# A change to a kernel

A Trainium2 kernel in raw Bass. Each change is traced through the code before it is run; then its result is given, and at the end why.

## The inputs

From the reference program:

~~~python
D_MODEL = 1024
BATCH = 1
SEQ = 256
DEPTH = 2
N_MIXERS = 2
N_MLSTM = (DEPTH + 1) // 2
N_HGRN = DEPTH // 2
CHUNK = 64
M_HEADS = 8
M_DV = D_MODEL // M_HEADS
M_DQK = M_DV // 2
M_QK = M_HEADS * M_DQK
M_V = M_HEADS * M_DV
M_PROJ = 2 * M_QK + 2 * M_V + 2 * M_HEADS
CONV_K = 4
IGATE_CAP = 15.0
HG_EXPAND = 128
HG_HEADS = D_MODEL // HG_EXPAND
HG_DK = HG_EXPAND
HG_DV = D_MODEL // HG_HEADS
HG_PROJ = 2 * HG_HEADS * HG_DK + 2 * D_MODEL
D_FF = 2816
N_EXPERTS = 8
TOP_K = 2
D_FF_EXPERT = D_FF // 2
EPS = 1e-6
NEG = -1e30
F_FLOOR = 1e-30
DEPTH_2 = 1
MEM_LEN = 256
MOBA_HEADS = 8
MOBA_HEAD_DIM = 64
MOBA_BLOCK = 256
MOBA_TOPK = 3
FOX_HEADS = 8
FOX_HEAD_DIM = 64
MEM_HEADS = 4
MEM_HEAD_DIM = 128
Q_BLOCK = 128
ROPE_THETA = 500000.0
ROPE_FRACTION_DIV = 4
N_BRANCHES = 3
D_FF_2 = ((-((-8 * D_MODEL) // 3)) + 255) // 256 * 256
NORM_EPS = 1e-6
MOBA_WIDTH = MOBA_HEADS * MOBA_HEAD_DIM
FOX_WIDTH = FOX_HEADS * FOX_HEAD_DIM
MEM_WIDTH = MEM_HEADS * MEM_HEAD_DIM
def setup_inputs(seed=0):
    out = dict(first_inputs(seed))
    for name, value in second_inputs(seed + 1).items():
        if name != "x":
            out[name + "_2"] = value
    return out
def setup_inputs(seed=0):
    import zlib
    import numpy as np
    out = dict(_drawn_inputs(seed))
    spreads = {}
    factors = {'norm1_w': 3.685,
     'norm2_w': 2.859,
     'm_i_bias': 8.0,
     'm_conv_b': 8.0,
     'm_norm_w': 6.537,
     'h_norm_w': 4.588,
     'g_q_moba_2': 4.199,
     'g_k_moba_2': 5.651,
     'g_q_fox_2': 4.697,
     'g_k_fox_2': 4.615,
     'g_q_mem_2': 8.0,
     'g_k_mem_2': 8.0,
     'g_mem_2': 5.847,
     'b_forget_2': 32.272}
    for name, (base, spread) in spreads.items():
        noise = np.random.default_rng([zlib.crc32(name.encode()), seed]).standard_normal(out[name].shape)
        drawn = base * np.exp(spread * noise) if base else spread * noise
        out[name] = jnp.asarray(drawn.astype(out[name].dtype))
    for name, factor in factors.items():
        out[name] = (out[name] * factor).astype(out[name].dtype)
    return out
~~~

## The kernel

This version passes the check below. Parts that the changes do not touch are left out, as marked.

~~~python
from contextlib import ExitStack
import numpy as np
import concourse.bass as bass
from concourse import mybir
SEQ, D = 256, 1024
KT = D // 128
TT = SEQ // 128
M_HEADS, M_DQK, M_DV = 8, 64, 128
M_QK, M_V = M_HEADS * M_DQK, M_HEADS * M_DV
H_HEADS, H_D = 8, 128
D_FF, N_EXPERTS = 2816, 8
D_GROUP = D_FF // 2
# ... lines 13 to 18 left out
N_RAW, N_HL = 3, 3
N_RAW_E = 6
UNIT = 2048
# ... lines 22 to 32 left out
PAIR_HEADS = 2 + 2 + 1 + 2 + 2 + 1 + 2 + 1
PAIR_FFN = PAIR_HEADS + 2 + 1 + 2 + 2
# ... lines 35 to 54 left out
ATT_UNITS = (gate_units(0) + gate_units(1) + gate_units(2)
# ... lines 56 to 59 left out
assert len(ATT_UNITS_IN) == N_PAIRS + 1 and len(ATT_UNITS) == ATT_INSIDE + 6
def att_bank(u):
    return 6 if u < ATT_INSIDE else (0, 2, 6)[(u - ATT_INSIDE) % 3]
FEATURE_TPS = (2, 4, 6, 8, 10, 12, 14, 22, 24)
QK_TPS = FEATURE_TPS[-2] - 7
FEATURE_PAIRS = (3, PAIR_HEADS + 1, PAIR_FFN - 1, PAIR_LEVELS - 1,
# ... lines 66 to 75 stand in the diff
    return 4 + h % 2
def t_bank_s(gh):
    return 2 * (gh % 2)
# ... lines 79 to 90 left out
assert len(H_ADA) == len(FFN_ADA) == 8
# ... lines 92 to 121 left out
def build(nc, t, out):
    fp, fr, bf, i32 = mybir.dt.float32, mybir.dt.float32r, mybir.dt.bfloat16, mybir.dt.int32
    ALU, ACT, AX = mybir.AluOpType, mybir.ActivationFunctionType, mybir.AxisListType
    ctx = ExitStack()
    with ctx:
# ... lines 127 to 129 left out
        def sem(name):
            return ctx.enter_context(nc.semaphore(name))
        raw = sb("raw", [128, N_RAW, UNIT])
        whi = sb("whi", [128, N_HL, UNIT], fr)
        wlo = sb("wlo", [128, N_HL, UNIT], fr)
        X = sb("X", [128, TT, D])
        AH = sb("AH", [128, KT, SEQ], fr)
        AL = sb("AL", [128, KT, SEQ], fr)
        HH = sb("HH", [128, 12, SEQ], fr)
        HL = sb("HL", [128, 12, SEQ], fr)
        acc = sb("acc", [128, 3, UNIT])
        GB = sb("GB", [128, 2, D])
# ... lines 142 to 146 left out
        adab = sb("adab", [128, 96])
        mod = sb("mod", [128, 4, KT])
        cond = sb("cond", [128, KT])
        wsm = sb("wsm", [128, KT, 88])
# ... lines 151 to 153 left out
        with ExitStack() as plain:
            AF = plain.enter_context(nc.sbuf_tensor("AF", [128, KT, SEQ], fp))
            TS = plain.enter_context(nc.sbuf_tensor("TS", [128, TT, D], fp))
            Z = plain.enter_context(nc.sbuf_tensor("Z", [128, 10240], fp))
        t_high = sb("t_high", [128, TT, D], fr)
        t_low = sb("t_low", [128, TT, D], fr)
# ... lines 160 to 162 left out
        ps = ctx.enter_context(nc.psum_tensor("ps", [128, 8, 512], fp))
# ... lines 164 to 179 left out
        gate_cur = col[:, 296:300].rearrange("p (i x) -> p i x", i=TT)
        crowd_f = col[:, 300:301]
        ms, nt = col[:, 240:256], col[:, 256:272]
# ... lines 183 to 189 stand in the diff
        rows_in, small_in, cst_in, x_in, late_in = (sem("rows_in"), sem("small_in"), sem("cst_in"), sem("x_in"),
                                                    sem("late_in"))
        vec_step, act_step = sem("vec_step"), sem("act_step")
        c_in, c_tp, late_small = sem("c_in"), sem("c_tp"), sem("late_small")
        cleared, ones_set, consts_set = sem("cleared"), sem("ones_set"), sem("consts_set")
        rows_t, vec_set, cond_set = sem("rows_t"), sem("vec_set"), sem("cond_set")
# ... lines 196 to 203 left out
        m_sc, m_exp, m_pt, m_o, heads_done = (sem("m_sc"), sem("m_exp"), sem("m_pt"), sem("m_o"), sem("heads_done"))
        h_act, h_vec, f_set, u_free = sem("h_act"), sem("h_vec"), sem("f_set"), sem("u_free")
# ... lines 206 to 212 stand in the diff
        pick_set, place_tp, place_set = sem("pick_set"), sem("place_tp"), sem("place_set")
        e_gather, e_high, e_in = sem("e_gather"), sem("e_high"), sem("e_in")
# ... lines 215 to 226 left out
        qk = Z[:, 0:2048].rearrange("p (k t) -> p k t", k=KT)
# ... lines 228 to 238 left out
        hq, hk, hb = acc[:, 0, :], acc[:, 1, :], acc[:, 2, :]
# ... lines 240 to 250 left out
        e_hid = acc[:, 1, :].rearrange("p (b j n) -> p b j n", b=2, j=TT)
# ... lines 252 to 255 left out
        raw_at = [raw[:, i, :] for i in range(N_RAW)] + [acc[:, 0, :], acc[:, 2, :], Z[:, 2048:4096]]
# ... lines 257 to 260 left out
        memx = tok(acc[:, 0, :])
# ... lines 262 to 278 left out
        class Walk:
# ... lines 280 to 285 left out
            def next_raw(self):
                s = self.slot
                self.slot = (s + 1) % self.depth
                self.uses[s] = self.uses[s] + 1
                return s, self.uses[s] * 16
# ... lines 291 to 298 left out
            def after_groups(self, n, pairs=8):
# ... lines 300 to 304 left out
                w.free_at = {(w.slot + k) % w.depth: (w_lo, w.unit - w.depth + k + 1) for k in range(w.depth)}
# ... lines 306 to 308 left out
        JOBS = [KT * COLS[j // 2][1] for j in range(12)] + [512 * KS[j % 3][1] for j in range(6)]
# ... lines 310 to 317 left out
        def _(sp):
            w = Walk()
            def load(w, src, n, view):
                slot, _ = w.next_raw()
                if slot in w.free_at:
                    s, v = w.free_at[slot]
                    sp.wait_ge(s, v)
                sp.dma_start(view(raw_at[slot][:, 0:n]), src).then_inc(raw_full[slot], 16)
                return slot
            def t_unit(w, wm, c0, n):
                slot = load(w, wm[:, 0:KT, c0:c0 + n], KT * n, lambda r: r.rearrange("p (k n) -> p k n", k=KT))
                u, _ = w.next_unit()
                w.free_at[slot] = (w_lo, u + 1)
            def m_unit(w, wm, k0, nk, c0, n=512):
                slot = load(w, wm[:, k0:k0 + nk, c0:c0 + n], nk * n, lambda r: r.rearrange("p (k n) -> p k n", k=nk))
                u, _ = w.next_unit()
                w.free_at[slot] = (w_lo, u + 1)
            def ada_unit(w, layer, chunk, k):
                slot = load(w, ada_w[layer][k, :, chunk * UNIT:(chunk + 1) * UNIT], UNIT, lambda r: r)
                w.ada += 1
                w.free_at[slot] = (ada_used, w.ada)
            def ada_two(w, layer, c0, m):
                src = ada_w[layer][2 * m:2 * m + 2, :, c0:c0 + D].rearrange("k p n -> p k n")
                slot = load(w, src, UNIT, lambda r: r.rearrange("p (k n) -> p k n", k=2))
                w.ada += 1
                w.free_at[slot] = (ada_used, w.ada)
            def m_matrix(w, wm, c0, chunks, kts=KT):
                for c in range(chunks):
                    for k0 in range(0, kts, 4):
                        m_unit(w, wm, k0, 4, c0 + 512 * c)
            def group(w, wg, wu, wd, side=lambda j: None):
# ... lines 349 to 353 left out
                for c in range(2):
                    for n, (k0, nk) in enumerate(KS):
                        m_unit(w, wd, k0, nk, 512 * c)
                        side(12 + 3 * c + n)
            def expert(w, e, j0, j1, later=0):
# ... lines 359 to 363 left out
                for wm, k0, nk, c0, n in units[j0:j1]:
                    m_unit(w, wm, k0, nk, c0, n)
            def half(w, names, e, side=lambda j: None):
                g, u, d = (t[n][0] for n in names)
                cut = slice(e * D_GROUP, (e + 1) * D_GROUP) if isinstance(e, int) else bass.ds(e * D_GROUP, D_GROUP)
# ... lines 369 to 374 stand in the diff
            taken = 0
# ... lines 376 to 388 stand in the diff
                if e == 0 and j in GATE_ADA:
                    ada_two(w, 0, 5 * D, GATE_ADA.index(j))
# ... lines 391 to 393 left out
            units += [lambda m=m: m_unit(w, h_in, 4 * (m % 2), 4, 2 * D + 512 * (m // 2)) for m in range(8)]
            units += [lambda m=m: m_unit(w, h_out, 4 * (m // 2), 4, 512 * (m % 2)) for m in range(4)]
            for u, unit in enumerate(units):
                unit()
                if u in H_ADA:
                    ada_unit(w, 1, 2, H_ADA.index(u))
            w.depth = N_RAW_E
            assert w.slot == 0
            expert(w, 0, 0, N_RAW)
            sp.wait_ge(heads_done, 2)
            expert(w, 0, N_RAW, N_RAW_E)
            with sp.Fori(0, N_EXPERTS - 1) as e:
                v = w.after_groups(e)
                sp.compute_val(e * (D * D_GROUP) * 4)
# ... lines 408 to 411 left out
            w.depth = N_RAW
            for k0 in (0, 4):
                m_unit(w, w_mkv, k0, 4, 0)
            sp.wait_ge(*w.free_at[N_RAW])
            sp.dma_start(memx, t["mem_2"][0].rearrange("(i p) n -> p i n", p=128)).then_inc(mem_in, 16)
            for k0 in (0, 4):
                m_unit(w, w_mkv, k0, 4, 512)
            for blk in QKV_ORDER:
                m_matrix(w, w_in2, Q_MEM if blk == 6 else 512 * blk, 1)
            for kind, b, c, k0 in ATT_UNITS:
                if kind == "g":
                    m_unit(w, w_in2, k0, 4, A_COL + D * b + 512 * c)
                else:
                    m_unit(w, w_br[b], 0, 4, 512 * c)
# ... lines 426 to 430 left out
            sp.dma_start(out_rows[:, :, 0:512], X[:, :, 0:512]).then_inc(out_done, 16)
            for i in range(TT):
                sp.wait_ge(out_ready, i + 2)
                sp.dma_start(out_rows[:, i, 512:D], X[:, i, 512:D]).then_inc(out_done, 16)
# ... lines 435 to 443 left out
        def _(act):
# ... lines 445 to 452 left out
            act.dma_start(X[:, :, :], t["x"][0].rearrange("(i p) n -> p i n", p=128)).then_inc(x_in, 16)
# ... lines 454 to 463 left out
            act.activation(cond[:, :], ps[:, 3, 0:8], ACT.Silu).then_inc(cond_set, 1)
            def hi(w, n=UNIT):
                s, full = w.next_raw()
                u, h = w.next_unit()
                act.wait_ge(raw_full[s], full)
                at_least(act, w_used, u - N_HL + 1)
                act.activation(whi[:, h, 0:n], raw_at[s][:, 0:n], ACT.Copy).then_inc(w_hi, 1)
# ... lines 471 to 473 left out
            def skip_raw(w, n):
                for _ in range(n):
                    w.next_raw()
# ... lines 477 to 482 left out
            def second_half(scale, shift=None, split=True):
# ... lines 484 to 497 left out
                ins.then_inc(half_set, 1)
# ... lines 499 to 644 left out
            act.wait_ge(mod_set, 1)
            second_half(scl, mod[:, 0, :])
            for g in range(2):
                act.dma_start(GB[:, g, :], t["ada_b"][0:1, D * (2 + 3 * g):D * (3 + 3 * g)].to_broadcast([128, D]))\
# ... lines 649 to 662 left out
            def values_out(c):
                act.wait_ge(w_used, 6 + 2 * c)
                bank = 2 * ((PAIR_HEADS - 6 + 2 * c) % 4)
# ... lines 666 to 670 left out
                act.sem_inc(ps_free, 1)
# ... lines 672 to 674 left out
            def output_gate(c):
# ... lines 676 to 678 left out
                act.sem_inc(ps_free, 1)
# ... lines 680 to 689 left out
            for slot in range(M_HEADS + 1):
# ... lines 691 to 702 left out
                take(M_SLOTS[slot])
                if slot >= 3:
                    squares_of(slot - 3)
            squares_of(M_HEADS - 2)
            features_high(vec[:, V_MNORM:V_MNORM + 8], (0,))
# ... lines 708 to 713 stand in the diff
                    skip_raw(w, 1)
            def skip_first(j):
                skip_ada(j)
                if j in GATE_ADA:
                    skip_raw(w, 1)
            for j in range(LEAD):
                hi(w)
                skip_first(j)
# ... lines 722 to 727 stand in the diff
            late = [(wsm[:, :, 40:48], wview(t["moe_router"][0]))]
            late += [(wsm[:, :, c0:c0 + 8], w_in2[:, :, F_LOGIT:F_LOGIT + 8]) for c0 in (48, 80)]
# ... lines 730 to 749 left out
            second_half(scl, mod[:, 0, :])
            act.dma_start(GB[:, 1, :], t["ada_b"][1:2, 5 * D:6 * D].to_broadcast([128, D])).then_inc(late_gate, 16)
            h_first = w.unit - LEAD
            def h_hi(u):
                hi(w)
                if u in H_ADA:
                    skip_raw(w, 1)
# ... lines 757 to 760 left out
            def forget_out(c):
                src = h_unit_pair(2 * c)
                cut = slice(1024 * c, 1024 * c + 1024)
                if c == 0:
                    act.wait_ge(l_mm, H_STEPS.index((0, "c")) + 1)
# ... lines 766 to 787 left out
            def level_out(c, s):
                n, masked = H_STEPS.index((c, s)), H_STEPS.index((c, 5))
# ... lines 790 to 865 left out
            act.dma_start(fwb, t["final_norm_w"].rearrange("(o n) -> o n", o=1).to_broadcast([128, D])).then_inc(late_in, 16)
# ... lines 867 to 901 left out
            def block_out(j):
# ... lines 903 to 905 left out
                act.sem_inc(ps_free, 1)
            def transposed_out(n):
# ... lines 908 to 913 left out
                act.sem_inc(ps_free, 1)
# ... lines 915 to 953 left out
            def gate(u):
# ... lines 955 to 959 left out
                act.sem_inc(ps_free, 1)
# ... lines 961 to 980 left out
        def _(pe):
            w = Walk()
            stage = [0]
            def pair(w):
                p, bank = w.next_pair()
                at_least(pe, ps_free, p - 3)
                return bank
# ... lines 988 to 1010 left out
            def m_unit(w, bank, k0, nk, kts, sh=AH, sl=AL, s0=0, n=512, tiles=TT, t0=0, between=lambda: None,
                       by_tile=False):
                u, h = w.next_unit()
                if sh is AH:
                    input_half(k0 // 4)
                pe.wait_ge(w_lo, u + 1)
                wh = whi[:, h, 0:nk * n].rearrange("p (k n) -> p k n", k=nk)
                wl = wlo[:, h, 0:nk * n].rearrange("p (k n) -> p k n", k=nk)
                for i in range(tiles):
                    for k in range(nk):
                        kk = k0 + k
                        cut = slice(128 * (t0 + i), 128 * (t0 + i + 1))
                        ins = three(ps[:, bank + i, 0:n], sh[:, s0 + kk, cut], sl[:, s0 + kk, cut], wh[:, k, :], wl[:, k, :],
                                    kk == 0, kk == kts - 1)
                    if i == 0:
                        between()
                        if by_tile:
                            ins.then_inc(tile_used, 1)
                ins.then_inc(w_used, 1)
# ... lines 1030 to 1034 left out
            def keep_busy(w, n, bank=None):
                if bank is None:
                    at_least(pe, ps_free, w.pair - 3)
                    bank = 2 * w.pb
                for _ in range(n):
                    pe.matmul(ps[:, bank, 0:SEQ], ident, ones[:, :], start=True, stop=True)
            def transposes(w, before=0):
                stage[0] += 1
                keep_busy(w, before)
                for q in range(2):
                    pe.wait_ge(ts_ready, 2 * stage[0] - 1 + q)
                    bank = pair(w)
                    for k in range(4):
                        for i in range(TT):
                            ins = pe.transpose(ps[:, bank + k // 2, SEQ * (k % 2) + 128 * i:SEQ * (k % 2) + 128 * (i + 1)],
                                               TS[:, i, 512 * q + 128 * k:512 * q + 128 * (k + 1)], ident)
                    ins.then_inc(tp_done, 1)
# ... lines 1052 to 1090 left out
            def expert(w, e, tiles):
# ... lines 1092 to 1133 left out
                for k0, nk in KS:
# ... lines 1135 to 1137 left out
                    m_unit(w, bank, k0, nk, FT, HH, HL, tiles=tiles)
                put_back(pair(w), 1)
            def two_experts(w, e):
# ... lines 1141 to 1159 left out
                for x in range(2):
# ... lines 1161 to 1163 left out
                    for c, (_, n) in enumerate(E_COLS):
                        gu_bank = pair(w)
                        for up in range(2):
                            for k0 in (0, 4):
                                if x == 0 and c == 0 and not up:
                                    pe.wait_ge(e_in, 2 * e + k0 // 4 + 1)
                                m_unit(w, gu_bank + up, k0, 4, KT, n=n, tiles=1, t0=x)
# ... lines 1171 to 1183 left out
                    for k0, nk in KS:
                        pe.wait_ge(e_hidden, 6 * e + 3 * x + 1 + k0 // 4)
                        m_unit(w, bank, k0, nk, FT, HH, HL, tiles=1, t0=x)
# ... lines 1187 to 1189 left out
                    for k0, nk in KS:
# ... lines 1191 to 1194 left out
                        m_unit(w, bank, k0, nk, FT, HH, HL, tiles=1, t0=x)
                gather(w, TT, (1,))
                put_back(pair(w), 1, 1)
            pe.wait_ge(cst_in, 16)
            pe.wait_ge(c_in, 16)
            bank = pair(w)
# ... lines 1201 to 1219 stand in the diff
            bank = pair(w)
            t_unit(w, bank)
            pe.wait_ge(small_in, 4 * 16)
            for k in range(KT):
                ins = pe.matmul(ps[0:40, gate_bank, 0:SEQ], wsm[:, k, 0:40], AF[:, k, :], start=k == 0, stop=k == KT - 1)
# ... lines 1225 to 1262 left out
            def m_gate_half(n):
                c, k0, i = n // 4, 4 * (n // 2 % 2), n % 2
                if i == 0:
                    if k0 == 0:
                        p, _ = w.next_pair()
                        if c:
                            pe.wait_ge(ps_free, p)
# ... lines 1270 to 1275 left out
                for k in range(4):
                    kk = k0 + k
                    ins = three(ps[:, 6 + i, :], AH[:, kk, 128 * i:128 * (i + 1)], AL[:, kk, 128 * i:128 * (i + 1)],
                                wh[:, k, :], wl[:, k, :], kk == 0, kk == KT - 1)
# ... lines 1280 to 1285 left out
            for slot in range(M_HEADS + 1):
# ... lines 1287 to 1292 left out
                if slot == M_HEADS - 1:
                    p, _ = w.next_pair()
                    pe.wait_ge(ps_free, p)
                    pe.wait_ge(ada_used, 16)
                    ada_rows(6, acc[:, 1, :], 0).then_inc(ada_sum, 1)
                if slot >= 1:
                    m_values(slot - 1)
# ... lines 1300 to 1307 stand in the diff
                    for i in range(TT):
                        ins = pe.transpose(ps[:, bank + k // 2, SEQ * (k % 2) + 128 * i:SEQ * (k % 2) + 128 * (i + 1)],
                                           TS[:, i, 512 * q + 128 * k:512 * q + 128 * (k + 1)], ident)
# ... lines 1311 to 1316 stand in the diff
            second_bank = pair(w)
# ... lines 1318 to 1329 stand in the diff
            def second_gate():
                pe.wait_ge(ada_used, 29)
                ada_rows(pair(w), acc[:, 2, :], 1024).then_inc(ada_sum, 1)
            group(w, second_gate)
            pe.wait_ge(ada_used, 32)
            ada_cols(pair(w), 0, acc[:, 0, :], 0, 16).then_inc(ada_sum, 1)
            group(w)
            transposes(w, 16)
            keep_busy(w, 4)
            new_input()
            assert w.pair == PAIR_LEVELS
            group_of = [a.rearrange("p (g t) -> p g t", g=16) for a in (hk, hq)]
            def level_product(c, s):
                n = H_STEPS.index((c, s))
# ... lines 1344 to 1348 left out
                else:
                    pe.wait_ge(l_kq, H_UPDATES.index((c, s)) + 1)
# ... lines 1351 to 1358 left out
            def value_product(c):
                n, last = H_STEPS.index((c, "o")), H_STEPS.index((c, 8))
# ... lines 1361 to 1372 left out
            def normed_transposes(c):
                n = H_STEPS.index((c, "t"))
# ... lines 1375 to 1382 left out
            def gate_sums(c):
                n = H_STEPS.index((c, "g"))
                pe.wait_ge(l_free[n % 2], n // 2)
                pe.wait_ge(ada_used, 40 + 8 * c)
                sums, n0 = ((acc[:, 1, :], 0), (late_sums, 1024))[c]
                ada_rows(h_step_bank(n), sums, n0).then_inc(l_mm, 1)
            def column_sums(c):
                n = H_STEPS.index((c, "c"))
                pe.wait_ge(l_free[n % 2], n // 2)
                pe.wait_ge(ada_used, 40 + 8 * c)
                sums, n0 = ((acc[:, 1, :], 1024), (late_sums, 0))[c]
                ada_cols(h_step_bank(n), 0, sums, n0, 8).then_inc(l_mm, 1)
# ... lines 1395 to 1406 left out
            for u in range(16):
                j = u // 2
                if u % 2 == 0:
                    pe.wait_ge(ps_free, PAIR_LEVELS - 3 + min(j, 1))
# ... lines 1411 to 1415 left out
                if u == 0:
                    pe.wait_ge(ps_free, PAIR_LEVELS)
# ... lines 1418 to 1500 left out
            pe.wait_ge(ps_free, w.pair)
# ... lines 1502 to 1559 left out
            def stream_half(u, i):
                kind, b, c, k0 = ATT_UNITS[u]
                if i == 0:
                    if kind == "b":
                        pe.wait_ge(t_y, 4 * b + 4)
                    if k0 == 0:
                        p, _ = w.next_pair()
                        pe.wait_ge(ps_free, p if u < ATT_INSIDE else p - 2)
# ... lines 1568 to 1599 left out
            pe.wait_ge(ps_free, w.pair)
# ... lines 1601 to 1620 left out
        def _(dve):
            steps = [0]
            def link_count(n):
                dve.sem_inc(vec_step, n)
# ... lines 1625 to 1628 left out
            def both(ins, s, n):
                ins.then_inc(s, 1)
                dve.wait_ge(s, n)
            def free(w, ins):
                w.next_pair()
                ins.then_inc(ps_free, 1)
                dve.wait_ge(ps_free, w.pair)
            def bank_of(w):
                return 2 * w.pb
# ... lines 1638 to 1646 left out
            def ada_unit(w, sums, k):
                s, full = w.next_raw()
                at_least(dve, ada_used, w.ada)
                dve.wait_ge(raw_full[s], full)
                if k == 0:
                    ins = dve.tensor_scalar(sums, raw_at[s], cond[:, 0:1], None, ALU.mult)
                else:
                    ins = dve.scalar_tensor_tensor(sums, raw_at[s], cond[:, k:k + 1], sums, ALU.mult, ALU.add)
                ins.then_inc(ada_used, 1)
                w.ada += 1
            def ada_two(w, sums, m):
                s, full = w.next_raw()
                at_least(dve, ada_used, w.ada)
                dve.wait_ge(raw_full[s], full)
                two = raw_at[s].rearrange("p (k n) -> p k n", k=2)
                if m == 0:
                    link(dve.tensor_scalar(sums, two[:, 0, :], cond[:, 0:1], None, ALU.mult))
                else:
                    link(dve.scalar_tensor_tensor(sums, two[:, 0, :], cond[:, 2 * m:2 * m + 1], sums, ALU.mult, ALU.add))
                dve.scalar_tensor_tensor(sums, two[:, 1, :], cond[:, 2 * m + 1:2 * m + 2], sums, ALU.mult, ALU.add)\
                   .then_inc(ada_used, 1)
                w.ada += 1
# ... lines 1669 to 1682 left out
            def normalise(src, by_parts=False):
                counts["sq"] += 2
                dve.wait_ge(sq_done, counts["sq"])
                if by_parts:
                    first = nt[:, 2:4]
                    link(dve.tensor_scalar(first, ss[:, 0:2], 1.0 / D, EPS, ALU.mult, ALU.add))
                    counts["sq"] += 2
                    dve.wait_ge(sq_done, counts["sq"])
                    root(2, D, first=first)
                else:
                    root(2, D)
                for q in range(2):
                    for i in range(TT):
                        cut = slice(512 * q, 512 * q + 512)
                        ins = dve.tensor_scalar(TS[:, i, cut], src[:, i, cut], rs[:, i:i + 1], None, ALU.mult)
                    ins.then_inc(ts_ready, 1)
                counts["ts"] += 2
            def features_low(w, scale, qs=(0, 1)):
                for q in qs:
# ... lines 1702 to 1714 left out
                    dve.sem_inc(ps_free, 1)
# ... lines 1716 to 1718 left out
            def to_features(w, scale, shift=None, split=True):
                for q in range(2):
                    counts["tp"] += 1
                    if q:
                        counts["half"] += 1
                        counts["set"] += 1
                        dve.wait_ge(half_set, counts["set"])
                        assert w.pair == FEATURE_PAIRS[counts["half"] - 1]
                        w.next_pair()
                        dve.sem_inc(ps_free, 1)
# ... lines 1729 to 1751 left out
                if not split:
                    dve.sem_inc(a_ready, 2)
# ... lines 1754 to 1757 left out
            def residual(w, c, used, gate=None, tile=None, s=None):
# ... lines 1759 to 1761 left out
                if tile is None:
                    dve.wait_ge(w_used, used)
                    if gate is None:
                        free(w, dve.tensor_tensor(X[:, :, cut], X[:, :, cut], ps[:, bank:bank + 2, :], ALU.add))
                        if s is not None:
                            dve.sem_inc(s, 1)
# ... lines 1768 to 1777 left out
                for i in range(TT):
# ... lines 1779 to 1784 left out
                    else:
                        link(dve.tensor_tensor(tmp[:, i, :], ps[:, bank + i, :], gate[:, cut], ALU.mult))
                        ins = dve.tensor_tensor(X[:, i, cut], X[:, i, cut], tmp[:, i, :], ALU.add)
# ... lines 1788 to 1790 left out
                dve.sem_inc(ps_free, 1)
# ... lines 1792 to 1797 left out
            def columns(w, m0, layer, f0):
                bank = bank_of(w)
                free(w, dve.tensor_tensor(mod[:, m0:m0 + 2, :], ps[:, bank, 0:16].rearrange("p (a k) -> p a k", a=2),
                                          adab[:, 48 * layer + f0:48 * layer + f0 + 16].rearrange("p (a k) -> p a k", a=2),
                                          ALU.add))
            def gate_rows(which, bank):
                return dve.tensor_tensor(GB[:, which, :].rearrange("p (b n) -> p b n", b=2), ps[:, bank:bank + 2, :],
                                         GB[:, which, :].rearrange("p (b n) -> p b n", b=2), ALU.add)
            def evac_t(w, c, done):
                dve.wait_ge(silu_done, done + c + 1)
                bank = bank_of(w)
                n = 2 * COLS[c][1]
                free(w, dve.tensor_tensor(hid[:, c % 2, 0:n], sil[:, c % 2, 0:n], ps[:, bank + 1, 0:n], ALU.mult))
# ... lines 1811 to 1845 left out
            dve.memset(wsm[:, :, :], 0.0).then_inc(cleared, 1)
            dve.memset(col[:, :], 0.0).then_inc(cleared, 1)
# ... lines 1848 to 1874 stand in the diff
            dve.wait_ge(small_in, 4 * 16)
            link(dve.tensor_scalar(bias8[0:8, 2:3], bias8[0:8, 0:1], 1.0 / 15.0, None, ALU.mult))
# ... lines 1877 to 1882 left out
            bank = bank_of(w)
            dve.tensor_copy(rows[:, 0, :], ps[0:8, bank, 0:SEQ])
            free(w, dve.tensor_scalar(rows[:, 1, :], ps[32:40, bank, 0:SEQ], bias8[32:40, 1:2], None, ALU.add))
# ... lines 1886 to 1889 left out
            link(dve.tensor_tensor_scan(rows[:, 2, :], ones[0:8, :], rows[:, 4, :], 0.0, ALU.mult, ALU.add))
# ... lines 1891 to 1893 left out
            dve.tensor_tensor(rows[:, 7, :], rows[:, 2, :], rows[:, 6, :], ALU.add).then_inc(g_vec, 1)
            take(M_BEFORE[6:7])
            def convolve(q):
                dve.wait_ge(w_used, 2 * q + 2)
                bank = bank_of(w)
                for tap in range(CONV_K):
                    for k in range(4):
# ... lines 1901 to 1903 left out
                        if tap == 0:
                            ins = dve.tensor_scalar(qk[:, kk, :], x_, wc, vec[:, V_CONVB + kk:V_CONVB + kk + 1],
                                                    ALU.mult, ALU.add)
                        else:
                            ins = dve.scalar_tensor_tensor(qk[:, kk, tap:], x_, wc, qk[:, kk, tap:], ALU.mult, ALU.add)
                    if tap < CONV_K - 1:
                        link(ins)
                free(w, ins)
                dve.sem_inc(conv_done, 1)
# ... lines 1913 to 1918 left out
            bank = bank_of(w)
            both(dve.tensor_copy(col[:, 48:80], ps[:, bank, 0:32]), cols_set, 1)
            w.next_pair()
            dve.sem_inc(ps_free, 1)
# ... lines 1923 to 1929 left out
            def m_divide(h):
# ... lines 1931 to 1939 left out
                both(ins, head_out, h + 1)
            def gate_heads(c):
                dve.wait_ge(ogs_set, c + 1)
                cut = slice(512 * c, 512 * c + 512)
                link(dve.scalar_tensor_tensor(og[:, :, cut], og[:, :, cut], 1.0, TS[:, :, cut], ALU.add, ALU.mult))
# ... lines 1945 to 1954 left out
            for slot in range(M_HEADS + 1):
# ... lines 1956 to 1961 left out
                if slot == M_HEADS - 1:
                    norm_heads(0).then_inc(hn_half, 1)
                take(M_SLOTS[slot])
            w.next_pair(), w.next_pair()
            dve.wait_ge(ada_sum, 2)
            dve.wait_ge(gate_in, 32)
            free(w, gate_rows(0, 6))
            m_divide(M_HEADS - 1)
            dve.sem_inc(heads_done, 1)
            features_low(w, vec[:, V_MNORM:V_MNORM + 8], (0,))
            gate_heads(1)
# ... lines 1973 to 1993 stand in the diff
            def first_columns():
                dve.wait_ge(ada_sum, 5)
                columns(w, 0, 1, 0)
                norm_scale(mod[:, 1, :], vec[:, V_NORM1 + 8:V_NORM1 + 16])
            def second_gate():
                dve.wait_ge(ada_sum, 4)
                free(w, gate_rows(1, bank_of(w)))
            w = groups(w, GB[:, 1, :], 3, x_part, side=ffn_ada, between=first_columns, hidden_out=second_gate)
            normalise(X, True)
            to_features(w, scl, mod[:, 0, :])
# ... lines 2004 to 2007 left out
            both(dve.tensor_scalar(lbc[:, 8:16], lbc[:, 0:8], -1.0, 1.0, ALU.mult, ALU.add), h_vec, 2)
            def decays(c):
                dve.wait_ge(f_set, c + 1)
                link(dve.tensor_scalar(h_decay(0, c), h_decay(0, c), F_FLOOR, None, ALU.max))
                for j in range(6):
                    two = h_decay(j, c).rearrange("p (n two) -> p n two", two=2)
                    link(dve.tensor_tensor(h_decay(j + 1, c), two[:, :, 0], two[:, :, 1], ALU.mult))
            def level_update(c, s):
                before = H_STEPS.index((c, s - 1))
# ... lines 2017 to 2023 left out
                if s < 8:
                    n = 512 // b
                    keys, queries = (a[:, cut].rearrange("p (n two b) -> p n two b", two=2, b=b) for a in (hk, hq))
                    d = decay.rearrange("p (n two) -> p n two", two=2)
# ... lines 2028 to 2037 left out
            def level_mask(c, s):
                n = H_STEPS.index((c, s))
                if s:
                    before = H_STEPS.index((c, s - 1))
# ... lines 2042 to 2049 left out
            def heads_out(c):
                n = H_STEPS.index((c, "o"))
# ... lines 2052 to 2055 left out
                dve.sem_inc(l_free[n % 2], 1)
# ... lines 2057 to 2069 left out
            def normed_low(c):
# ... lines 2071 to 2080 left out
                dve.sem_inc(l_free[n % 2], 1)
# ... lines 2082 to 2154 left out
            dve.sem_inc(heads_done, 1)
# ... lines 2156 to 2236 left out
            def expert_low(v, n, tiles):
                for q in range(2):
                    dve.wait_ge(e_high, n + q + 1)
                    low, high = (a[:, 4 * q:4 * q + 4, 0:128 * tiles] for a in (AL, AH))
                    dve.tensor_tensor(low, features_of(bank_of(v), 4, tiles), high.bitcast(fp), ALU.subtract).then_inc(e_in, 1)
                    v.next_pair()
                    dve.wait_ge(e_in, n + q + 1)
                    dve.sem_inc(ps_free, 1)
            def expert(v, e, tiles):
                first = v.unit - LEAD
                def product(c):
                    dve.wait_ge(e_silu, 3 * e + c + 1)
                    dve.wait_ge(w_used, first + 4 * c + 4)
                    _, _ = v.next_pair()
# ... lines 2251 to 2256 left out
                    dve.sem_inc(ps_free, 2)
                def split(c):
# ... lines 2259 to 2265 left out
                    dve.sem_inc(ps_free, 1)
                def output_low(c):
# ... lines 2268 to 2274 left out
                    dve.sem_inc(ps_free, 1)
                def add_back(c):
# ... lines 2277 to 2283 left out
                    ins.then_inc(ps_free, 1)
                for j in range(LEAD, 18 + LEAD):
                    lo(v, E_JOBS[j % 18])
                    if j == 3:
                        dve.wait_ge(place_set, e + 1)
                        v.next_pair()
                        dve.sem_inc(ps_free, 1)
# ... lines 2291 to 2309 left out
            def two_experts(v, e):
                first = v.unit - LEAD
                banks = [2 * ((v.pb + i) % 4) for i in range(E_PAIRS_2)]
                def product(x, c):
# ... lines 2314 to 2319 left out
                    dve.sem_inc(ps_free, 2 if (x, c) == (1, 0) else 1)
                def split(x, c):
# ... lines 2322 to 2327 left out
                    if c != 1:
                        dve.sem_inc(ps_free, 2 if c == 0 else 1)
                def output_low(x, c):
# ... lines 2331 to 2335 left out
                    dve.sem_inc(ps_free, 1)
                def add_back(x, c):
# ... lines 2338 to 2343 left out
                    ins.then_inc(ps_free, 1)
                def next_low(q):
# ... lines 2346 to 2350 left out
                    dve.sem_inc(ps_free, 1)
                for x in range(2):
                    for j in range(LEAD, 18 + LEAD):
# ... lines 2354 to 2356 left out
                        if x == 0 and j == 3:
                            dve.wait_ge(place_set, e + 1)
                            dve.sem_inc(ps_free, 1)
# ... lines 2360 to 2387 left out
            def experts(tiles):
                base = steps[0]
                with dve.Fori(0, N_EXPERTS) as e:
                    steps[0] = base + e * LINKS
                    dve.wait_ge(ps_free, w.pair + e * E_PAIRS)
# ... lines 2393 to 2396 left out
            with dve.Else():
                base = steps[0]
                with dve.Fori(0, N_EXPERTS // 2) as e:
                    steps[0] = base + e * LINKS
                    dve.wait_ge(ps_free, w.pair + e * E_PAIRS_2)
                    two_experts(w.after_groups(2 * e, E_PAIRS_2 // 2), e)
                steps[0] = base
                dve.wait_ge(ps_free, w.pair + N_EXPERTS // 2 * E_PAIRS_2)
                dve.sem_inc(ps_free, N_EXPERTS * E_PAIRS - N_EXPERTS // 2 * E_PAIRS_2)
# ... lines 2406 to 2409 left out
            dve.wait_ge(ps_free, w.pair)
# ... lines 2411 to 2438 left out
            def forget_sums():
# ... lines 2440 to 2449 left out
                dve.tensor_scalar(fox_r, fcum, cst[:, C_FOX:C_FOX + 1], cst[:, C_FOX + 1:C_FOX + 2],
                                  ALU.mult, ALU.add).then_inc(fcum_set, 1)
# ... lines 2452 to 2535 left out
            def finish(u):
                kind, _, _, k0 = ATT_UNITS[u]
# ... lines 2538 to 2569 left out
            dve.sem_inc(ts_ready, 2)
# ... lines 2571 to 2596 left out
~~~

## The check

Each version is built for the chip and then run in the instruction-level simulator with its race detector on. The run must end, and the outputs must be finite and agree with the reference within bounds. A version can fail by a data race, a semaphore race, a deadlock, NaN or inf, wrong values, a read of memory that it has not written, or a refusal by the build. The simulator fills memory that was never written with NaN and refuses most reads of bytes that still belong to an earlier tile.

## Change 1, to the kernel above

~~~diff
--- before.py
+++ after.py
@@ -66,10 +66,11 @@
                  PAIR_MOE - 7, PAIR_MOE + E_PAIRS * N_EXPERTS + 1, PAIR_MOE + E_PAIRS * N_EXPERTS + 2 + 2 + 1,
                  PAIR_FFN2 - 5, PAIR_FFN2 - 1)
 M_BEFORE = "wwaawwwwwwawawaa"
-M_SLOTS = ("a", "aw", "a", "aw", "a", "aw", "w", "", "")
+M_SLOTS = ("a", "aw", "", "w", "", "w", "w", "", "")
 M_HALVES = ((0, 1), (2,), (3,), (4,), (5,), (6,), (7,), ())
 M_STREAM = M_BEFORE + "".join(M_SLOTS)
-assert M_STREAM.count("a") == 12 and M_STREAM.count("w") == 14
+assert M_STREAM.count("a") == 8 and M_STREAM.count("w") == 14
+PE_ADA = (2, 5, 7)
 def m_bank_s(h):
     return 2 * (h % 2)
 def m_bank_o(h):
@@ -183,7 +184,7 @@
         raw_full = [sem(f"raw_full{i}") for i in range(N_RAW_E)]
         w_hi, w_lo = sem("w_hi"), sem("w_lo")
         w_used = sem("w_used")
-        ada_used = sem("ada_used")
+        ada_used, ada_pe = sem("ada_used"), sem("ada_pe")
         ada_sum, gate_in, late_gate = sem("ada_sum"), sem("gate_in"), sem("late_gate")
         ps_free = sem("ps_free")
         silu_done, hid_done = sem("silu_done"), sem("hid_done")
@@ -206,7 +207,7 @@
         l_kq, l_mm, l_free = sem("l_kq"), sem("l_mm"), [sem("l_free0"), sem("l_free1")]
         n_ts, n_high, h_ready = sem("n_ts"), sem("n_high"), sem("h_ready")
         mem_in, sum_clear = sem("mem_in"), sem("sum_clear")
-        half_set, hn_half, mod_set = sem("half_set"), sem("hn_half"), sem("mod_set")
+        half_set, hn_half, mod_set, mod_sum = sem("half_set"), sem("hn_half"), sem("mod_set"), sem("mod_sum")
         head_out = sem("head_out")
         at_clear = sem("at_clear")
         tokens_set, crowd_set = sem("tokens_set"), sem("crowd_set")
@@ -369,6 +370,8 @@
                 group(w, wview(g[:, cut]), wview(u[:, cut]), wview(d[cut, :]), side)
             for k in range(KT):
                 ada_unit(w, 0, 0, k)
+                if k in PE_ADA:
+                    w.free_at[(w.slot - 1) % w.depth] = (ada_pe, PE_ADA.index(k) + 1)
             units = [lambda c=c: t_unit(w, m_in, 256 * c, 256) for c in range(4)]
             units += [lambda m=m: m_unit(w, m_in, 4 * (m % 2), 4, 2 * M_QK + 512 * (m // 2)) for m in range(8)]
             units += [lambda m=m: m_unit(w, m_out, 4 * (m // 2), 4, 512 * (m % 2)) for m in range(4)]
@@ -376,13 +379,13 @@
             for kind in M_STREAM:
                 if kind == "a" and w.ada < 16:
                     ada_unit(w, 0, 1, w.ada - 8)
-                elif kind == "a":
-                    ada_two(w, 0, 4 * D, w.ada - 16)
                 else:
                     units[taken]()
                     taken += 1
             for unit in units[taken:]:
                 unit()
+            for m in range(4):
+                ada_two(w, 0, 4 * D, m)
             def ffn_ada(e, j):
                 if j in FFN_ADA:
                     ada_unit(w, 1, e, FFN_ADA.index(j))
@@ -708,6 +711,7 @@
             squares_of(M_HEADS - 1)
             root(8, 8)
             his(w, 2)
+            skip_raw(w, 4)
             features_high(vec[:, V_MNORM:V_MNORM + 8], (1,))
             def skip_ada(j):
                 if j in FFN_ADA:
@@ -722,6 +726,7 @@
                 if j == 0:
                     first_squares(0)
             second_squares(0)
+            act.wait_ge(mod_set, 2)
             second_half(scl, mod[:, 2, :])
             act.dma_start(GB[:, 0, :], t["ada_b"][1:2, 2 * D:3 * D].to_broadcast([128, D])).then_inc(gate_in, 16)
             w.pair, w.pb = PAIR_FFN, PAIR_FFN % 4
@@ -1201,19 +1206,25 @@
             ada_bank = pair(w)
             pe.transpose(ps[:, ada_bank + 1, 0:8], TS[V_C:V_C + 8, 1, 0:128], cst[V_C:V_C + 8, C_ID + V_C:C_ID + V_C + 8])\
               .then_inc(c_tp, 1)
+            def ada_unit(n):
+                k = PE_ADA[n]
+                pe.wait_ge(raw_full[k % N_RAW], 16 * (k // N_RAW + 1))
+                for f in range(16):
+                    o = ps[:, ada_bank, 16 * (n + 1) + f:16 * (n + 1) + f + 1]
+                    ins = pe.matmul(o, raw_at[k % N_RAW][:, 128 * f:128 * (f + 1)], cond[:, k:k + 1], start=True, stop=True)
+                ins.then_inc(ada_pe, 1)
+            pe.wait_ge(cond_set, 1)
+            ada_unit(0)
             pe.wait_ge(rows_in, 11 * 16)
             pe.transpose(ps[:, bank, 0:128], TS[:, 1, 0:128], ident)
             pe.transpose(ps[:, bank + 1, 0:96], TS[0:96, 1, 128:256], cst[0:96, C_ID:C_ID + 96]).then_inc(rows_t, 1)
             transposes(w)
             pe.wait_ge(ones_set, 1)
-            pe.wait_ge(ada_used, 5)
-            keep_busy(w, 6)
-            pe.wait_ge(ada_used, 6)
-            keep_busy(w, 6)
+            ada_unit(1)
+            keep_busy(w, 4)
             pe.wait_ge(ada_used, 7)
-            keep_busy(w, 4)
-            pe.wait_ge(ada_used, 8)
             ada_cols(ada_bank, 0, acc[:, 0, :], 0, 16).then_inc(ada_sum, 1)
+            ada_unit(2)
             keep_busy(w, 9)
             new_input()
             gate_bank = pair(w)
@@ -1300,8 +1311,6 @@
             assert w.pair == PAIR_HEADS
             stage[0] += 1
             head_banks = pair(w), pair(w)
-            sum_bank = pair(w)
-            first_bank = pair(w)
             def normed_half(q):
                 bank = head_banks[q]
                 for k in range(4):
@@ -1311,6 +1320,7 @@
                 ins.then_inc(tp_done, 1)
             pe.wait_ge(hn_half, 1)
             normed_half(0)
+            first_bank = pair(w)
             keep_busy(w, 7, first_bank)
             new_input()
             m_unit(w, first_bank, 0, 4, KT)
@@ -1318,12 +1328,13 @@
             m_unit(w, second_bank, 0, 4, KT)
             pe.wait_ge(ts_ready, 2 * stage[0])
             normed_half(1)
+            m_unit(w, first_bank, 4, 4, KT)
+            m_unit(w, second_bank, 4, 4, KT, by_tile=True)
             pe.wait_ge(ada_used, 20)
+            sum_bank = pair(w)
             ada_cols(sum_bank, 0, acc[:, 1, :], 1024, 8)
             ada_cols(sum_bank, 8, acc[:, 2, :], 0, 8).then_inc(ada_sum, 1)
-            m_unit(w, first_bank, 4, 4, KT)
-            m_unit(w, second_bank, 4, 4, KT, by_tile=True)
-            transposes(w, 12)
+            transposes(w, 8)
             keep_busy(w, 4)
             new_input()
             assert w.pair == PAIR_FFN
@@ -1848,27 +1859,39 @@
             dve.memset(vx[:, :, :, 128:129].rearrange("p i h o -> p (i h) o"), 1.0)
             dve.wait_ge(cleared, 2)
             dve.wait_ge(cond_set, 1)
-            for k in range(KT):
-                ada_unit(w, acc[:, 0, :], k)
-                if k == 1:
+            def ada_elsewhere(w):
+                dve.wait_ge(ada_used, w.ada)
+                dve.wait_ge(ada_pe, PE_ADA.index(w.ada) + 1)
+                dve.sem_inc(ada_used, 1)
+                w.ada += 1
+            for k in range(KT - 1):
+                if k in PE_ADA:
+                    w.next_raw()
+                    ada_elsewhere(w)
+                else:
+                    ada_unit(w, acc[:, 0, :], k)
+                if k == 4:
                     dve.wait_ge(rows_t, 1)
                     dve.tensor_copy(vec[:, :], ps[:, 0, 0:128]).then_inc(vec_set, 1)
                     free(w, dve.tensor_copy(adab[:, :], ps[:, 1, 0:96]))
                     dve.wait_ge(vec_set, 1)
                     dve.tensor_scalar(vec[:, V_MNORM:V_MNORM + 8], vec[:, V_MNORM:V_MNORM + 8], 0.5, None, ALU.mult)
-                if k == 3:
                     normalise(X)
+            w.next_raw()
             def take(order):
                 for kind in order:
-                    if kind == "a" and w.ada < 16:
+                    if kind == "a":
                         ada_unit(w, acc[:, 1, :], w.ada - 8)
-                    elif kind == "a":
-                        ada_two(w, acc[:, 2, 0:D], w.ada - 16)
                     else:
                         lo(w)
             take(M_BEFORE[0:1])
             dve.wait_ge(ada_sum, 1)
-            columns(w, 0, 0, 0)
+            ada_elsewhere(w)
+            bank = bank_of(w)
+            sums = ps[:, bank, 0:16 + 16 * len(PE_ADA)].rearrange("p (g f) -> p f g", f=16)
+            two = mod[:, 0:2, :].rearrange("p a k -> p (a k)")
+            both(dve.tensor_reduce(two, sums, AX.X, ALU.add), mod_sum, 1)
+            free(w, dve.tensor_tensor(two, two, adab[:, 0:16], ALU.add))
             norm_scale(mod[:, 1, :], vec[:, V_NORM1:V_NORM1 + 8])
             dve.sem_inc(mod_set, 1)
             to_features(w, scl, mod[:, 0, :])
@@ -1973,21 +1996,25 @@
             counts["ts"] += 2
             norm_heads(1).then_inc(ts_ready, 2)
             los(w, 2)
+            ada_two(w, acc[:, 2, 0:D], 0)
             features_low(w, vec[:, V_MNORM:V_MNORM + 8], (1,))
+            for m in range(1, 4):
+                ada_two(w, acc[:, 2, 0:D], m)
             def ffn_ada(e, j):
                 if j in FFN_ADA:
                     ada_unit(w, acc[:, e, :], FFN_ADA.index(j))
                 if e == 0 and j in GATE_ADA:
                     ada_two(w, acc[:, 2, D:2 * D], GATE_ADA.index(j))
-            dve.wait_ge(ada_sum, 3)
-            columns(w, 2, 0, 24)
             def ffn_start():
                 for j in range(LEAD):
                     lo(w)
                     ffn_ada(0, j)
             out_matrix(w, ffn_start, 1, units=(3, 4), ready=2)
+            normalise(X, True)
+            dve.wait_ge(ada_sum, 3)
+            columns(w, 2, 0, 24)
             norm_scale(mod[:, 3, :], vec[:, V_NORM2:V_NORM2 + 8])
-            normalise(X, True)
+            dve.sem_inc(mod_set, 1)
             to_features(w, scl, mod[:, 2, :])
             dve.tensor_tensor(lbc[:, 0:8], vec[:, V_LB:V_LB + 8], vec[:, V_LB:V_LB + 8], ALU.subtract)\
                .then_inc(h_vec, 1)
~~~

### Trace

1. The hunks, in order.
- `M_SLOTS` loses four "a" entries; the assert becomes 8. `PE_ADA = (2, 5, 7)` is new.
- Semaphores `ada_pe` and `mod_sum` are new.
- SP: `free_at` for chunk-0 loads 2, 5, 7 becomes `ada_pe`. The four `ada_two` loads move behind all mLSTM units.
- ACT: `skip_raw(w, 4)` after `his(w, 2)`; `act.wait_ge(mod_set, 2)` before the second `second_half`.
- PE start: `ada_unit(n)` puts matmuls into `ada_bank` columns 16 to 63; the warm-up waits change.
- PE output projection: `first_bank = pair(w)` comes after `normed_half(0)`; `sum_bank` comes after the four `m_unit` calls.
- DVE start: `ada_elsewhere`, normalise moved to k == 4, `tensor_reduce` into `mod`.
- DVE later: `ada_two` around `features_low`; `columns(w, 2, 0, 24)` after `out_matrix`.

2. Stream counts. `M_BEFORE` has 6 "a" and 10 "w"; the new `M_SLOTS` has 2 and 4. That gives 8 and 14, as asserted. SP then issues the last 2 of 16 units and 4 `ada_two` loads. ACT does `his(w, 2)` and skips 4; DVE does `los(w, 2)` and four `ada_two`, each with `next_raw`. All walks agree, and `ada_used` ends at 8 + 8 + 4 = 20.

3. Raw slots for the PE units. Chunk-0 loads use slot k % 3, so k = 2, 5, 7 use slots 2, 2, 1. PE waits `raw_full[2] >= 16`, `raw_full[2] >= 32`, `raw_full[1] >= 48`, which match uses 1, 2, 3. After `next_raw`, `(w.slot - 1) % w.depth` is the slot just loaded, so load 5 waits `ada_pe >= 1`, and the next users of slots 2 and 1 wait for 2 and 3. No load overwrites bytes that PE is still reading.

4. Does the start deadlock? DVE at k = 2 waits `ada_pe >= 1`. PE's first unit needs only `cond_set` and load 2. DVE runs k = 3 and 4, then waits `rows_t`, which PE issues right after that unit. `normalise(X)` gives `ts_ready`, PE transposes, and the second unit gives `ada_pe` 2 for k = 5. k = 6 makes `ada_used` 7, PE runs `ada_cols` and the third unit, and DVE's last `ada_elsewhere` gets `ada_pe` 3. No cycle. `normalise` overwrites TS only after `rows_t`, so the staged rows have been read.

5. Values of the new sum. Each matmul has `raw_at[...][:, 128*f:128*(f+1)]` stationary and `cond[:, k:k+1]` moving, which yields feature 128f + m on partition m. Columns 0..15 hold the ones-sum of acc, and 16..31, 32..47, 48..63 the three PE units. The view `"p (g f) -> p f g"` with f = 16 covers 64 columns and reduces over g = 4. Every matmul uses `start=True` and none accumulates. The Trainium skill on PSUM says `first_mm` clears bits and not data, so the groups sharing the bank survive. `both` orders the reduce before the add, and the DVE read follows `ada_sum` 1 and `ada_pe` 3. The values come out right.

6. Is `ada_used` ambiguous now that DVE also uses `sem_inc`? `ada_elsewhere` first waits `ada_used >= w.ada`, and the next `ada_unit` applies `at_least` at the raised count. Value 7 therefore means that units 0 to 6 are finished.

7. Pair numbering at the output projection. `PAIR_HEADS` = 13 and `PAIR_FFN` = 20. `pair` waits `at_least(pe, ps_free, p - 3)`; `m_gate_half` waits `ps_free, p` for everything earlier, so p counts from zero. Bank is 2 * (p % 4).
- New: heads p = 13, 14 (banks 2, 4); `first_bank` p = 15 (bank 6, `ps_free` 12); `second_bank` p = 16 (bank 0, 13); `sum_bank` p = 17 (bank 2, 14); transposes 18 and 19.
- Old: `sum_bank` p = 15 (bank 6); `first_bank` p = 16 (bank 0, 13).
DVE frees in the new order, with `out_matrix` at 15 and 16 and `columns` at 17, and ends at 20 with the asserts intact.

8. Who used bank 6 before p = 15? In slot 7 PE does `p, _ = w.next_pair()` (p = 12, since the total is 13 afterwards), `pe.wait_ge(ps_free, p)` and `ada_rows(6, acc[:, 1, :], 0)`. The rows go to banks 6 and 7; `gate_rows` reads `ps[:, bank:bank + 2, :]` with bank 6. DVE executes it after its slot loop: `dve.wait_ge(ada_sum, 2)`, `dve.wait_ge(gate_in, 32)`, `free(w, gate_rows(0, 6))`. Only that `free` raises `ps_free` to 13.

9. What does PE wait for before it writes bank 6 again? After `assert w.pair == PAIR_HEADS` it takes head pairs (10 and 11), waits `hn_half >= 1`, runs `normed_half(0)`, and takes `first_bank` at `ps_free >= 12`. That was already met in slot 7. Next is `keep_busy(w, 7, first_bank)`. With a bank given, the function skips its own wait and issues `pe.matmul(ps[:, 6, 0:SEQ], ident, ones[:, :], ...)` seven times.

10. Could `hn_half` order it? DVE increments it from `norm_heads(0)` in slot `M_HEADS - 1`, before slot 8 and before `gate_rows`. Could the first `m_unit` order it? Its `input_half(0)` wait depends on `features_low(..., (0,))`, which follows `gate_rows` on DVE, but it comes after `keep_busy`. Could `m_values(7)` in slot 8? Its lines are left out, but DVE issues `m_divide(M_HEADS - 1)` after `gate_rows`, and nothing printed makes PE wait on it before `keep_busy`. In the old order `first_bank` had p = 16 and needed `ps_free` 13, exactly the increment of `gate_rows`. The re-numbering drops that ordering.

11. Effect. PE writes columns 0..255 of bank 6 on all partitions while DVE may still have to read that bank for `GB[:, 0, :]`. The Trainium skill on PSUM states that a TensorE write and a VectorE read of one bank and quadrant at the same time raise `PSUM_COLLISION`; a write landing earlier replaces the gate rows. Nothing orders the two.

12. Remaining places. `sum_bank` (bank 2) needs `ps_free` 14, released by `features_low` of the first half after the high part was read. `acc[:, 1, :]` is next rewritten in the e = 1 half, after `ada_sum` 3. ACT's `mod_set` 2 follows the second `norm_scale`. These close.

13. Forecast. The start-up rewrite holds. The one fault is the unordered PE write and DVE read of PSUM bank 6, visible to a race detector on any schedule in which no left-out wait orders them. The expected failure is a data race.

Verdict before the run: it fails with a data race (chance of passing: 8 in 100).

### Result

The version failed with a data race.

~~~text
PsumBankConflict: PSUM bank conflict (core 0): DVE READ(ps) and the earlier PE WRITE(ps) both use PSUM bank 6, partitions 0-31, and nothing orders them: the earlier instruction is PE instruction #581 and engine DVE is only synchronized with PE instructions through #563.
Prior Instruction I-2899 :  PE Matmult out=[dt.float32@ps_set+3072:[[4096, 128], [1, 256]]] in=[dt.float32@ones_set:[[256, 128], [1, 256]], dt.float32@cst_set:[[1472, 128], [1, 128]]] start_tensor_calc=True stop_tensor_calc=True tile_size=(128, 128) tile_position=(0, 0) 
Current Instruction I-9565 : DVE TensorTensor wait:S[gate_in]>=32 out=[dt.float32@GB_set:[[2048, 128], [1, 1024]]] in=[dt.float32@ps_set+3072:[[4096, 128], [1, 1024]], dt.float32@GB_set:[[2048, 128], [1, 1024]]] op=AluOpType.add  update:S[ps_free]++1
~~~

## Trying a fix

Steps 8 to 11 found this fault: PE #581 is a `keep_busy(w, 7, first_bank)` matmul in bank 6, and DVE I-9565 is `gate_rows(0, 6)`. The new pair 15 waits only for `ps_free` 12; the repair supplies 13, `PAIR_HEADS`, at that line.

~~~diff
--- before.py
+++ after.py
@@ -1322,4 +1322,5 @@
             normed_half(0)
             first_bank = pair(w)
+            pe.wait_ge(ps_free, PAIR_HEADS)
             keep_busy(w, 7, first_bank)
             new_input()
~~~

The thirteenth release of `ps_free` is attached to `gate_rows(0, 6)`, so the filler matmuls and the projection start after its read of banks 6 and 7. No cycle appears: that read needs `ada_sum` 2 and `gate_in` 32, and PE gave its part in slot 7. The old order waited for 13 too. No count or tile changes. The remaining risk is a second fault in the moved sums, which the first stop may have hidden. Chance of passing: 85 in 100.

The patched version passed the check.

The run confirms that with 13 releases of `ps_free` awaited the conflict is gone, and that no second fault stood behind it in this check; the patched version was not run on a chip. The patch cures the fault. `normed_half(0)` keeps its earlier place, and the overlap of the seven `keep_busy` matmuls with `gate_rows` and with the DVE work just before it is given up. The start-up hunks and the moved sums ran only together, so none is proven alone.

## Why change 1 failed

The rule that decides the case is in the message and in the Trainium skill's PSUM page: two engines that use one bank and quadrant need an order between them. By that page an overlap on a chip raises an error and mostly gives wrong reads; by the code, a warm-up matmul that lands first overwrites the sums.

Before the change, the warm-up wrote bank 0, and its wait for 13 also kept the later `sum_bank` writes off bank 6.

The trace in hindsight. The forecast was right, and steps 8 to 10 decided it. The result settles the open point of steps 10 and 13: no left-out wait, such as one in `m_values(7)`, makes PE wait for `gate_rows` before `keep_busy`. Step 10 rested there on left-out lines, and step 12's placing of the bank-2 release partly so.

To carry over. When a kernel that rotates PSUM pairs has its `pair` calls re-ordered, recompute each moved pair's number, bank and `ps_free` threshold, and check that the threshold, or another wait before the first write, covers the release of that bank's last use, also where a pinned bank was used outside the rotation.
